# A change to a kernel

A Trainium2 kernel in Tile. Each change is traced through the code before it is run; then its result is given, and at the end why.

## The inputs

From the reference program:

~~~python
D_MODEL = 1024
BATCH = 1
SEQ = 1024
DEPTH = 1
D_MIX = D_MODEL
D_SGU = D_MIX // 2
SGU_GROUPS = 4
SGU_GROUP_DIM = D_SGU // SGU_GROUPS
CHUNK = 128
N_HEADS = 8
HEAD_DIM = (D_MIX - D_SGU) // N_HEADS
N_KV_HEADS = 2
GQA_GROUP = N_HEADS // N_KV_HEADS
ROT_DIM = HEAD_DIM // 4
ROPE_THETA = 500000.0
IDX_HEADS = 8
IDX_DIM = 64
TOPK_MAX = 256
Q_BLOCK = 128
D_FF = 4 * D_MODEL
EPS = 1e-6
COL_SIZES = (D_SGU, D_SGU,
             N_HEADS * HEAD_DIM,
             N_KV_HEADS * HEAD_DIM,
             N_KV_HEADS * HEAD_DIM,
             IDX_HEADS * IDX_DIM,
             IDX_DIM,
             IDX_HEADS)
D_IN = sum(COL_SIZES)
_first_inputs = first_inputs
_narrow_inputs = first_inputs
RWKV_WIDTH = D_MODEL // 2
RWKV_HEAD = 64
RWKV_HEADS = RWKV_WIDTH // RWKV_HEAD
DECAY_LORA = 64
AAA_LORA = 64
GATE_LORA = 128
LNX_EPS = 64e-5
DECAY_SCALE = math.exp(-0.5)
SSM_WIDTH = D_MODEL // 2
SSM_GROUP = 16
SSM_GROUPS = SSM_WIDTH // SSM_GROUP
SSM_STATE = 64
def setup_inputs(seed=0):
    out = dict(first_inputs(seed))
    for name, value in second_inputs(seed + 1).items():
        if name != "x":
            out[name + "_2"] = value
    return out
def setup_inputs(seed=0):
    import zlib
    import numpy as np
    out = dict(_drawn_inputs(seed))
    spreads = {}
    factors = {}
    for name, (base, spread) in spreads.items():
        noise = np.random.default_rng([zlib.crc32(name.encode()), seed]).standard_normal(out[name].shape)
        drawn = base * np.exp(spread * noise) if base else spread * noise
        out[name] = __import__('jax').numpy.asarray(drawn.astype(out[name].dtype))
    for name, factor in factors.items():
        out[name] = (out[name] * factor).astype(out[name].dtype)
    return out
~~~

## The kernel

This version passes the check below. Parts that the changes do not touch are left out, as marked.

~~~python
import math
from contextlib import ExitStack
import concourse.bass as bass
import concourse.tile as tile
from concourse import mybir
F32 = mybir.dt.float32
F32R = mybir.dt.float32r
I32 = mybir.dt.int32
AF = mybir.ActivationFunctionType
OP = mybir.AluOpType
AX = mybir.AxisListType
PSUM = bass.MemoryType.PSUM
DRAM = bass.MemoryType.DRAM
S = 1024
D = 1024
HALF = 512
P = 128
EPS = 1e-6
ROPE = [500000.0 ** (-j / 16) for j in range(0, 16, 2)]
NOT_CAUSAL = -3.0e38
TAKEN = -3.3e38
BETWEEN = -3.2e38
MASKED = -1.0e30
WRAW = 3
ROWS = 2
URGENT = 1000000
# ... lines 27 to 37 stand in the diff
    def urgent(self):
        return self.tc.high_priority(URGENT)
    def split(self, hi, lo, src):
        with self.urgent():
            self.nc.scalar.copy(hi, src)
            self.nc.gpsimd.tensor_tensor(lo, src, hi.bitcast(F32), op=OP.subtract)
    def mm3(self, ps, a, b, start, stop):
        nc = self.nc
        nc.tensor.matmul(ps, a[0], b[0], start=start, stop=False)
        nc.tensor.matmul(ps, a[0], b[1], start=False, stop=False)
        nc.tensor.matmul(ps, a[1], b[0], start=False, stop=stop)
# ... lines 49 to 57 stand in the diff
        ss = self.tiny.tile([P, 1], F32, name="ss")
        junk = self.sm.tile([P, 1040], mybir.dt.bfloat16, name="sm")[:, :n]
        self.nc.scalar.activation(junk, x, AF.Square, accum_out=ss)
        return self.rstd(ss, 1, 1.0 / n, EPS)
    def load_w(self, w, k0, nk, c0, n):
        nc = self.nc
        next(self.background, None)
# ... lines 65 to 69 left out
    def transpose(self, out, in_):
        self.nc.tensor.transpose(out, in_, self.ident)
# ... lines 72 to 75 left out
        for key, row in rows:
# ... lines 77 to 79 left out
        ps = self.tp.tile([P, 512], F32, name="tp")
# ... lines 81 to 84 left out
        for key, row in rows:
# ... lines 86 to 90 left out
        row = self.rowp.tile([P, D], F32, name="row")
        for a in range(2):
            ps = self.mm.tile([P, 512], F32, name="mm")
# ... lines 94 to 99 left out
        pss = [self.mm.tile([P, 512], F32, name="mm") for j in range(4)]
# ... lines 101 to 115 left out
    def setup(self):
        nc, I = self.nc, self.I
        self.background = iter(())
        self.consts = self.pool("consts")
        self.tiny = self.pool("tiny", bufs=4)
        self.tinyS = self.pool("tinyS", bufs=4)
        self.wraw = self.pool("wrawp", bufs=WRAW)
        self.whl = self.pool("whlp", bufs=4)
        self.hT = self.pool("hTp", bufs=12)
        self.acc = self.pool("accp", bufs=4)
        self.rowp = self.pool("rowpp", bufs=ROWS)
        self.sm = self.pool("smp", bufs=4)
# ... lines 128 to 140 stand in the diff
        self.v_d = [d.tile([P, 128], F32, name=f"v_d{t}") for t in range(8)]
        self.ya_d = [d.tile([P, 512], F32, name=f"ya_d{t}") for t in range(8)]
        self.x_d = [d.tile([P, D], F32, name=f"x_d{t}") for t in range(8)]
        self.z_d = [[d.tile([P, n, HALF], F32, name=f"z_d{h}{g}") for g, n in enumerate((4, 4, 4, 2))] for h in range(2)]
        self.u_d = [d.tile([512, 512], F32, name=f"u_d{h}") for h in range(2)]
        self.gate_d = [[d.tile([P, HALF], F32, name=f"gate_d{f}_{h}") for h in range(2)] for f in range(16)]
        self.y_d = [d.tile([P, 4, HALF], F32, name=f"y_d{h}") for h in range(2)]
        self.y5_d = [d.tile([512, 512], F32, name=f"y5_d{h}") for h in range(2)]
    def norm_T(self, row, scale, bias=None):
# ... lines 150 to 159 left out
                ts = [self.hT.tile([P, 2, 512], F32R, name="hT") for kt in range(8)]
            q = slice(jj * 256, jj * 256 + 256)
            for k2 in range(0, 8, 2):
                ps = self.mm.tile([P, 512], F32, name="mm")
# ... lines 164 to 169 left out
                    p, f = ps[:, kk * 256:kk * 256 + 256], self.sm.tile([P, 520], F32, name="sm")[:, :256]
# ... lines 171 to 178 left out
    def rows_of(self, src):
        def row(j):
            x = self.rowp.tile([P, D], F32, name="row")
            self.nc.sync.dma_start(x, src(j))
            return x, x
        return row
    def rows_in(self, tiles):
        return lambda j: (tiles[j], self.rowp.tile([P, D], F32, name="row"))
    def cols_setup(self, pool):
        nc, I = self.nc, self.I
        self.col = {}
        self.stage_cols(pool, "cols1", [
            ("c", I["c"][0]), ("ada", I["b_ada"][0]), ("s1", I["g_pre_mix"][0]), ("G1", I["g_post_mix"][0]),
            ("s2", I["g_pre_ffn"][0]), ("G2", I["g_post_ffn"][0]), ("goa", I["g_out_sgu"][0]),
            ("gob", I["g_out_attn"][0]), ("bs", I["b_spatial"][0].rearrange("g t -> (g t)")),
            ("n1", I["norm1_g_2"][0]), ("n2", I["norm2_g_2"][0]), ("nf", I["norm_f_g_2"])])
        self.stage_cols(pool, "cols2", [
            ("mu", I["mu_shift_2"][0]), ("bglu", I["b_glu_2"][0]), ("w0", I["w0_2"][0]), ("a0", I["a0_2"][0]),
            ("k_k", I["k_k_2"][0]), ("k_a", I["k_a_2"][0]), ("r_k", I["r_k_2"][0].rearrange("h n -> (h n)")),
            ("lnw", I["lnx_w_2"][0]), ("lnb", I["lnx_b_2"][0])])
        self.sh1, self.sh2 = self.col["ada"][:, 0:8], self.col["ada"][:, 24:32]
        for key in ("s1", "s2", "G1", "G2", "goa", "gob", "bs", "n1", "n2", "nf", "mu", "bglu", "w0", "a0", "k_k", "k_a", "r_k", "lnw", "lnb"):
            setattr(self, key, self.col[key])
        self.cact = self.consts.tile([P, 8], F32, name="cact")
        nc.scalar.activation(self.cact, self.col["c"], AF.Sigmoid)
        nc.vector.tensor_tensor(self.cact, self.cact, self.col["c"], op=OP.mult)
    def rope_setup(self, tmp):
        nc, I = self.nc, self.I
        c = self.consts
        pi = tmp.tile([8, P], I32, name="posi")
        nc.sync.dma_start(pi, I["positions"][0].rearrange("(n p) -> n p", p=P))
        pf = tmp.tile([8, P], F32, name="posf")
        nc.vector.tensor_copy(pf, pi)
        ps = self.tp.tile([P, 512], F32, name="tp")
        nc.tensor.transpose(ps[:, :8], pf, self.ident[:8, :8])
        posc = tmp.tile([P, 8], F32, name="posc")
        nc.scalar.copy(posc, ps[:, :8])
        ang = tmp.tile([P, 8, 8], F32, name="ang")
        for j in range(8):
            nc.vector.tensor_scalar(ang[:, :, j], posc, float(ROPE[j]), None, op0=OP.mult)
        self.cos = c.tile([P, 8, 8], F32, name="cos")
        self.sin = c.tile([P, 8, 8], F32, name="sin")
        self.sincos(self.sin, ang, 0.0, tmp, "rs")
        self.sincos(self.cos, ang, 0.25, tmp, "rs")
    def ada_cols(self, j, raws, accs):
        nc, w = self.nc, self.I["w_ada"][0]
        acc = None
        for k in range(8):
            raw = raws()
            nc.sync.dma_start(raw, w[k * P:(k + 1) * P, j * D:(j + 1) * D])
            with self.urgent():
                if k == 0:
                    acc = accs()
                    nc.vector.tensor_scalar(acc, raw, self.cact[:, 0:1], None, op0=OP.mult)
# ... lines 233 to 247 stand in the diff
        g = self.col[name]
        self.nc.vector.scalar_tensor_tensor(g, m, add, g, op0=OP.add, op1=OP.mult)
    def sgu_setup(self, pool):
        nc, I = self.nc, self.I
        self.wsT = pool.tile([P, 4, P], F32, name="wsT")
        w = self.acc.tile([P, D], F32, name="acc")
        v = w.rearrange("p (a g s) -> p a g s", a=2, g=4)
        nc.sync.dma_start(v[:, 0], I["w_spatial"][0].rearrange("g t s -> t g s"))
        lower = self.sm.tile([P, 520], F32, name="sm")[:, :P]
        nc.gpsimd.memset(lower, 1.0)
        nc.gpsimd.affine_select(lower, lower, pattern=[[-1, P]], compare_op=OP.is_ge, fill=0.0, base=0,
                                channel_multiplier=1)
        nc.vector.tensor_tensor(v[:, 1], v[:, 0], lower[:, None, :].to_broadcast([P, 4, P]), op=OP.mult)
        ps = self.tp.tile([P, 512], F32, name="tp")
        for g in range(4):
            self.transpose(ps[:, g * P:(g + 1) * P], v[:, 1, g, :])
        nc.scalar.copy(self.wsT.rearrange("p g s -> p (g s)"), ps)
        self.gv = pool.tile([P, 512], F32, name="gv")
        self.bcast_rows(self.gv, I["g_sgu_v"][0], 512)
    def proj(self, h, xn, name):
        nc, w = self.nc, self.I["w_in"][0]
        c0, n = {"u": (0, 512), "v": (512, 512), "q": (1024, 512), "kvq": (1536, 512), "qkw": (2048, 328)}[name]
        pss = self.token_major(w, 8, c0, n, xn)
        with self.urgent():
# ... lines 272 to 306 stand in the diff
        x1, x2 = v[:, :, 0:8], v[:, :, 8:16]
        c = self.cos[:, tt, None, :].to_broadcast([P, nh, 8])
        s = self.sin[:, tt, None, :].to_broadcast([P, nh, 8])
        t = self.ropep.tile([P, 2, 8, 8], F32, name="rope")
        a, b = t[:, 0, :nh, :], t[:, 1, :nh, :]
        nc.gpsimd.tensor_tensor(a, x2, s, op=OP.mult)
        nc.gpsimd.tensor_tensor(b, x1, s, op=OP.mult)
        nc.vector.tensor_tensor(x1, x1, c, op=OP.mult)
        nc.vector.tensor_tensor(x1, x1, a, op=OP.subtract)
# ... lines 316 to 347 stand in the diff
            src = self.smS.tile([P, 512], F32, name="smS")
            nc.sync.dma_start(src[:, :64], self.qk_d[tt][:, 1152:1216])
            hl = self.smr.tile([P, 512], F32R, name="smr")
            nc.scalar.copy(hl[:, 0:64], src[:, :64])
            nc.scalar.copy(hl[:, 64:128], src[:, :64])
            nc.gpsimd.tensor_tensor(hl[:, 128:192], src[:, :64], hl[:, 0:64].bitcast(F32), op=OP.subtract)
            nc.gpsimd.tensor_copy(hl[:, 192:256], hl[:, 128:192])
            ps = self.tp.tile([P, 512], F32, name="tp")
            self.transpose(ps[:, :128], hl[:, 0:128].bitcast(F32))
            self.transpose(ps[:, 128:256], hl[:, 128:256].bitcast(F32))
            nc.scalar.copy(self.kiT[:, :, tt * P:(tt + 1) * P], ps[:, :256].rearrange("p (a t) -> p a t", a=2))
    def kv_stack(self, tts):
        nc = self.nc
        for tt in tts:
            src = self.smS.tile([P, 512], F32, name="smS")
            nc.sync.dma_start(src[:, :128], self.qk_d[tt][:, 512:640])
            nc.sync.dma_start(src[:, 128:256], self.v_d[tt])
            k3 = src[:, :128].rearrange("p (h d) -> p h d", h=2)
            hl = self.smr.tile([P, 512], F32R, name="smr")
            h4 = hl.rearrange("p (h a b d) -> p h a b d", h=2, a=2, b=2)
            nc.scalar.copy(h4[:, :, 0, 0, :], k3)
            nc.scalar.copy(h4[:, :, 0, 1, :], k3)
            nc.gpsimd.tensor_tensor(h4[:, :, 1, 0, :], k3, h4[:, :, 0, 0, :].bitcast(F32), op=OP.subtract)
            nc.gpsimd.tensor_copy(h4[:, :, 1, 1, :], h4[:, :, 1, 0, :])
            ps = self.tp.tile([P, 512], F32, name="tp")
            for i in range(4):
                self.transpose(ps[:, i * P:(i + 1) * P], hl[:, i * P:(i + 1) * P].bitcast(F32))
            nc.vector.tensor_copy(self.kT[:, :, tt * P:(tt + 1) * P], ps.rearrange("p (i t) -> p i t", i=4))
            v3 = src[:, 128:256].rearrange("p (h d) -> p h d", h=2)
            nc.scalar.copy(self.vhl[:, tt, :, 0:64], v3)
            nc.gpsimd.tensor_tensor(self.vhl[:, tt, :, 64:128], v3, self.vhl[:, tt, :, 0:64].bitcast(F32),
                                    op=OP.subtract)
    def q_stack(self, tt, c0):
        nc = self.nc
        src = self.smS.tile([P, 512], F32, name="smS")
        nc.sync.dma_start(src, self.qk_d[tt][:, c0:c0 + 512])
        q = self.qT.tile([P, 8, P], F32R, name="qT")
        for a in range(2):
            s3 = src[:, a * 256:(a + 1) * 256].rearrange("p (h d) -> p h d", h=4)
            hl = self.smr.tile([P, 512], F32R, name="smr")
# ... lines 388 to 390 left out
            ps = self.tp.tile([P, 512], F32, name="tp")
# ... lines 392 to 395 left out
    def index_score(self, tt):
        nc = self.nc
        n = (tt + 1) * P
        sc = self.score.tile([P, n], F32, name=f"score{tt}")
        self.sel[tt] = sc
        if tt >= 2:
# ... lines 402 to 404 left out
            for b in range(nb):
                s = slice(b * w, (b + 1) * w)
                for h in range(8):
                    ps = self.tp.tile([P, 512], F32, name="tp")
                    nc.tensor.matmul(ps[:, :w], q[:, h, :], self.kiT[:, 0, s], start=True, stop=False)
                    nc.tensor.matmul(ps[:, :w], q[:, h, :], self.kiT[:, 1, s], start=False, stop=True)
                    r = self.smS.tile([P, 512], F32, name="smS")
                    nc.scalar.activation(r[:, :w], ps[:, :w], AF.Relu, scale=0.125)
                    wh = self.wi[:, tt, h:h + 1]
                    if h == 0:
                        nc.vector.tensor_scalar(sc[:, s], r[:, :w], wh, None, op0=OP.mult)
                    else:
                        nc.vector.scalar_tensor_tensor(sc[:, s], r[:, :w], wh, sc[:, s], op0=OP.mult, op1=OP.add)
            fill = NOT_CAUSAL
        else:
            nc.gpsimd.memset(sc[:, :n], 0.0)
# ... lines 421 to 437 stand in the diff
        sc = self.sel[tt]
        q = self.q_stack(tt, 0)
        nb = (n + 511) // 512
        w = n // nb
        tl = (tt % 4) * P
        for hp in range(4):
# ... lines 444 to 450 stand in the diff
                    s = slice(b * w, (b + 1) * w)
                    ps = self.tp.tile([P, 512], F32, name="tp")
                    nc.tensor.matmul(ps[:, :w], q[:, h, :], self.kT[:, 2 * kv, s], start=True, stop=False)
                    nc.tensor.matmul(ps[:, :w], q[:, h, :], self.kT[:, 2 * kv + 1, s], start=False, stop=True)
                    nc.vector.tensor_tensor_reduce(p[:, s], ps[:, :w], sc[:, s], 1.0, -3.4e38, op0=OP.add, op1=OP.max,
                                                   accum_out=mx[:, b:b + 1])
                nm = self.tinyS.tile([P, 1], F32, name="nm")
# ... lines 458 to 463 left out
                rs = self.tinyS.tile([P, 1], F32, name="rsu")
                nc.vector.reciprocal(rs, su)
                nc.vector.tensor_scalar(p[:, :n], p[:, :n], rs, None, op0=OP.mult)
            o = self.tp.tile([P, 512], F32, name="tp")[:, :256]
            for sb in range(tt + 1):
                ps = self.tp.tile([P, 512], F32, name="tp")[:, :256]
                for g in range(2):
                    self.transpose(ps[:, g * P:(g + 1) * P], ps_[g][:, sb * P:(sb + 1) * P])
                t = self.pT.tile([P, 2, 256], F32R, name="pT")
# ... lines 473 to 476 left out
            t = self.smS.tile([P, 512], F32, name="smS")
# ... lines 478 to 481 left out
    def mix_gated(self, h):
# ... lines 483 to 485 left out
            t = self.rowp.tile([P, D], F32, name="row")
# ... lines 487 to 490 left out
        for k in range(4):
            ps = self.mm.tile([P, 512], F32, name="mm")
            for j in range(4):
                self.transpose(ps[:, j * P:(j + 1) * P], ya[j][:, k * P:(k + 1) * P])
            t = self.hT.tile([P, 2, 512], F32R, name="hT")
            f = self.sm.tile([P, 520], F32, name="sm")[:, :512]
            nc.vector.tensor_scalar(f, ps, self.goa[:, k:k + 1], None, op0=OP.mult)
            self.split(t[:, 0], t[:, 1], f)
            mT.append((t[:, 0], t[:, 1]))
        return mT
    def mix_out(self, h, mT, ybT):
        nc = self.nc
        ps = self.mm.tile([P, 512], F32, name="mm")
# ... lines 504 to 519 stand in the diff
            nc.vector.scalar_tensor_tensor(f, ybT[k], self.gob[:, k:k + 1], pr, op0=OP.mult, op1=OP.mult)
            self.split(t[:, 0], t[:, 1], f)
            mT.append((t[:, 0], t[:, 1]))
# ... lines 523 to 525 left out
    def token_out(self, w, aT):
        os = []
        for cb in range(2):
            pss = self.token_major(w, 8, cb * 512, 512, aT, cb == 1)
            for j in range(4):
                if cb == 0:
                    os.append(self.acc.tile([P, D], F32, name="acc"))
# ... lines 533 to 535 left out
    def residual(self, h, os, cols, src):
        nc = self.nc
        G = self.expand(cols)
        for j in range(4):
            o = os[j]
            x = self.rowp.tile([P, D], F32, name="row")
# ... lines 542 to 546 left out
    def ffn(self, hT, w_up, w_down, blocks=range(8), acc=None):
        nc = self.nc
        acc = acc or []
        for fb in blocks:
# ... lines 551 to 556 left out
                    ps = self.mm.tile([P, 512], F32, name="mm")
# ... lines 558 to 560 left out
                    r = self.sm.tile([P, 520], F32, name="sm")[:, :512]
# ... lines 562 to 564 left out
                    t = self.hT.tile([P, 2, 512], F32R, name="hT")
                    self.split(t[:, 0], t[:, 1], r)
                    fT.append((t[:, 0], t[:, 1]))
            def down(cb, jj):
                pss = [self.mm.tile([P, 512], F32, name="mm") for j in range(2)]
# ... lines 570 to 574 left out
                for j in range(2):
                    if fb == 0 and cb == 0:
                        acc.append(self.acc.tile([P, D], F32, name="acc"))
# ... lines 578 to 595 left out
        return acc
    def xrow(self, h):
# ... lines 598 to 653 stand in the diff
                self.mix_residual(0, rows)
                hT = self.norm_T(self.rows_in(rows), self.s2, self.sh2)
                p0 = tc.cur_priority
                acc = self.ffn(hT, I["w_ff1"][0], I["w_ff2"][0])
                mT = self.mix_gated(1)
                self.residual(0, acc, self.G2, lambda tt: self.x_d[tt])
                self.kT = self.k16.tile([P, 4, S], F32R, name="k16")
                self.vhl = self.vp.tile([P, 8, 2, P], F32R, name="vhl")
                with tc.high_priority(tc.cur_priority - p0):
# ... lines 663 to 677 stand in the diff
            self.rwkv_pools(st)
            for tt in range(4):
                self.rwkv(tt)
        with ExitStack() as st:
            self.s5_pools(st)
            self.s5(0)
        hT = self.norm_T(self.rows_in(rows), self.s2, self.sh2)
        acc = self.ffn(hT, I["w_ff1"][0], I["w_ff2"][0])
# ... lines 686 to 697 left out
        hA = self.norm_T(self.rows_in(os), self.n2)
        w = I["w_ff_up_2"][0], I["w_ff_down_2"][0]
        acc = self.ffn(hA, *w, range(7))
        first = self.hT, self.acc
        self.hT, self.acc = self.pool("hT2", 12), self.pool("acc2", 4)
# ... lines 703 to 705 left out
        self.hT, self.acc = first
        self.ffn(hA, *w, range(7, 8), acc)
        self.hT, self.acc = second
        hB = self.norm_T(self.rows_in(os), self.n2)
# ... lines 710 to 716 left out
        big = 1.5 * 2.0 ** 23
# ... lines 718 to 721 left out
        nc.vector.tensor_scalar(n, n, big, None, op0=OP.add)
# ... lines 723 to 742 left out
                ps = self.mm.tile([P, 512], F32, name="mm")
# ... lines 744 to 750 left out
        z = self.sm.tile([P, 520], F32, name="sm")
        if f < 14:
            zz = self.sm.tile([P, 520], F32, name="sm")[:, :512]
# ... lines 754 to 767 left out
        nc, I = self.nc, self.I
# ... lines 769 to 815 left out
    def rwkv(self, tt):
# ... lines 817 to 820 left out
        V = nc.vector
# ... lines 822 to 830 left out
            return self.tp.tile([P, 512], F32, name="tp")
# ... lines 832 to 835 left out
        zr, zk, zv = big("zr"), big("zk"), big("zv")
# ... lines 837 to 846 left out
        sg, a = big("sg"), big("a")
# ... lines 848 to 853 left out
        A, Ai = big("A"), big("Ai")
        for kt in range(4):
            V.tensor_tensor_scan(A[:, kt, :], self.reset, sg[:, kt, :], 0.0, op0=OP.mult, op1=OP.add)
        V.tensor_tensor(sg, A, sg, op=OP.subtract)
        nc.scalar.activation(sg, sg, AF.Exp, scale=-C)
        nc.scalar.activation(Ai, A, AF.Exp, scale=C)
        nc.scalar.activation(A, A, AF.Exp, scale=-C)
        Ae = rk.tile([P, 4, 2], F32, name="Ae")
        V.tensor_copy(Ae, A.rearrange("p k (c t) -> p k c t", c=2)[:, :, :, 63])
        kk, sq = big("kk"), ew()
        V.tensor_tensor(kk, zk, bc(self.k_k), op=OP.mult)
        nc.scalar.activation(sq, kk, AF.Square)
        pss = ps512()
        for kt in range(4):
# ... lines 868 to 874 stand in the diff
                             inv[:, i:i + 1].to_broadcast([P, 64]), self.ident, start=True, stop=True)
        V.tensor_tensor(kk, kk, k4(pi), op=OP.mult)
        PR = rk.tile([P, 2, 4, P], F32, name="PR")
        V.tensor_tensor(PR[:, 0], kk, sg, op=OP.mult)
        V.tensor_tensor(kk, kk, a, op=OP.mult)
        Bt, Kt = kk, Ai
        V.tensor_tensor(Bt, kk, Ai, op=OP.mult)
        V.scalar_tensor_tensor(a, a, -1.0, bc(self.k_a), op0=OP.add, op1=OP.mult)
        V.scalar_tensor_tensor(a, a, 1.0, zk, op0=OP.add, op1=OP.mult)
        V.tensor_tensor(Kt, a, Ai, op=OP.mult)
# ... lines 885 to 932 left out
        V.tensor_tensor(zr, zr, bc(self.r_k), op=OP.mult)
        V.tensor_tensor(zr, zr, a, op=OP.mult)
        nc.tensor.matmul(pb, self.blk, flat(zr), start=True, stop=True)
        V.tensor_tensor(W, k4(pb), zv, op=OP.mult)
        V.tensor_tensor(W, W, bc(self.lnb), op=OP.add)
        V.tensor_tensor(W, W, k4(pg), op=OP.mult)
        V.tensor_tensor(G1, k4(pg), bc(self.lnw), op=OP.mult)
        T = rk.tile([P, 8, 32], F32, name="T")
        tmp = rk.tile([P, 8, 32], F32, name="Ttmp")
# ... lines 942 to 969 left out
        pr = ps512()
# ... lines 971 to 987 left out
        py = [ps512(), ps512()]
# ... lines 989 to 1013 left out
        V.tensor_reduce(mu, y, axis=AX.X, op=OP.add)
# ... lines 1015 to 1018 left out
        V.tensor_reduce(var, y2, axis=AX.X, op=OP.add)
# ... lines 1020 to 1024 left out
        V.tensor_tensor(G1, k4(po), G1, op=OP.mult)
        V.tensor_tensor(G1, G1, W, op=OP.add)
        nc.sync.dma_start(self.y_d[h][:, :, tok], G1)
    def s5_setup(self, st):
        nc, I, tc = self.nc, self.I, self.tc
        V, G = nc.vector, nc.gpsimd
        d = self.dram
        self.in_d = d.tile([P, 16, 2, P], F32, name="in_d")
        self.toep_d = d.tile([P, 32, P], F32, name="toep_d")
        self.out_d = d.tile([P, 16, 2, P], F32, name="out_d")
        self.rot_d = d.tile([P, 2, 16, 64], F32, name="rot_d")
# ... lines 1036 to 1038 left out
            ps = self.tp.tile([P, 512], F32, name="tp")
# ... lines 1040 to 1056 left out
        t0, t1, mag, ang, co, si = (p.tile([P, 16], F32, name=n) for n in ("t0", "t1", "mag", "ang", "co", "si"))
        V.tensor_tensor(t0, dt, are, op=OP.mult)
# ... lines 1059 to 1075 left out
        self.rho = self.consts.tile([P, 16], F32, name="rho")
        V.tensor_tensor(t0, mag, mag, op=OP.mult)
        V.tensor_tensor(t0, t0, t0, op=OP.mult)
        V.tensor_tensor(self.rho, t0, t0, op=OP.mult)
# ... lines 1080 to 1100 stand in the diff
        V.tensor_tensor(den, t0, t1, op=OP.add)
        V.reciprocal(den, den)
# ... lines 1103 to 1131 left out
        E = p.tile([P, 16, 2, P], F32, name="E")
        E5 = E.rearrange("p q x (s c) -> p q x s c", s=8)
# ... lines 1134 to 1140 stand in the diff
                v = I[n][0][16 * a:16 * a + 16].rearrange("(q e) c s -> e q c s", e=2)
                for e in range(2):
                    nc.sync.dma_start(src[:, e, :], v[e])
# ... lines 1144 to 1183 stand in the diff
        nc.sync.dma_start(self.out_d, E)
    def s5_pools(self, st):
# ... lines 1186 to 1189 left out
        self.rot = c.tile([P, 2, 16, 64], F32, name="rot")
# ... lines 1191 to 1339 left out
def kernel(**inputs):
# ... lines 1341 to 1345 left out
    I = {k: nc.dram_tensor(k, v.shape, mybir.dt.from_np(v.dtype), kind="ExternalInput").ap() for k, v in arrays.items()}
# ... lines 1347 to 1351 left out
~~~

## The check

Each version is built for the chip and then run in the instruction-level simulator with its race detector on. The run must end, and the outputs must be finite and agree with the reference within bounds. A version can fail by a data race, a semaphore race, a deadlock, NaN or inf, wrong values, a read of memory that it has not written, or a refusal by the build. The simulator fills memory that was never written with NaN and refuses most reads of bytes that still belong to an earlier tile. Tile gives a tile its slot at its first write; tiles of one tag take their slots in the order in which the code first writes them, while other ready work may be reordered; a deadlock over slots is found when the kernel is built.

## Change 1, to the kernel above

~~~diff
--- before.py
+++ after.py
@@ -27,11 +27,10 @@
 class Kernel:
     def __init__(self, ctx, tc, I, out):
         self.ctx, self.tc, self.nc, self.I, self.out = ctx, tc, tc.nc, I, out
-    def pool(self, name, bufs=1, space=None, st=None):
-        st = st or self.ctx
-        if space is None:
-            return st.enter_context(self.tc.tile_pool(name=name, bufs=bufs))
-        return st.enter_context(self.tc.tile_pool(name=name, bufs=bufs, space=space))
+    def pool(self, name, bufs=1, space=None, st=None, **kw):
+        if space is not None:
+            kw["space"] = space
+        return (st or self.ctx).enter_context(self.tc.tile_pool(name=name, bufs=bufs, **kw))
     def bcast_rows(self, dst, src_row, n):
         ap = bass.AP(tensor=src_row.tensor, offset=src_row.offset, ap=[[0, P], [1, n]])
         self.nc.sync.dma_start(dst, ap)
@@ -49,9 +48,9 @@
     def rstd(self, ss, n, scale, eps, tiny=None):
         nc = self.nc
         tiny = tiny or self.tiny
-        m = tiny.tile([P, 8], F32, name="ms")
+        m = tiny.tile([P, 16], F32, name="ms")
         nc.gpsimd.tensor_scalar(m[:, :n], ss, scale, eps, op0=OP.mult, op1=OP.add)
-        r = tiny.tile([P, 8], F32, name="rs")
+        r = tiny.tile([P, 16], F32, name="rs")
         nc.gpsimd.tensor_tensor(r[:, :n], m[:, :n], self.mhalf[:, :n], op=OP.pow)
         return r[:, :n]
     def row_rstd(self, x, n):
@@ -128,13 +127,13 @@
         self.mm = self.pool("mm", bufs=4, space=PSUM)
         self.tp = self.pool("tp", bufs=4, space=PSUM)
         self.dram = self.pool("scratch", space=DRAM)
-        self.mhalf = self.consts.tile([P, 8], F32, name="mhalf")
+        self.mhalf = self.consts.tile([P, 16], F32, name="mhalf")
         nc.vector.memset(self.mhalf, -0.5)
         jp = self.acc.tile([P, P], I32, name="acc")
         nc.gpsimd.iota(jp, pattern=[[1, P]], base=0, channel_multiplier=-1)
         self.ident = self.consts.tile([P, P], F32, name="ident")
         nc.vector.tensor_scalar(self.ident, jp, 0.0, None, op0=OP.is_equal)
-        self.ones = self.consts.tile([P, 1], F32, name="ones")
+        self.ones = self.consts.tile([P, P], F32, name="ones")
         nc.vector.memset(self.ones, 1.0)
         d = self.dram
         self.qk_d = [d.tile([P, 1216], F32, name=f"qk_d{t}") for t in range(8)]
@@ -233,15 +232,15 @@
                 else:
                     nc.vector.scalar_tensor_tensor(acc, raw, self.cact[:, k:k + 1], acc, op0=OP.mult, op1=OP.add)
             yield
-        ps = self.tp.tile([P, 512], F32, name="tp")
+        ps = self.mm.tile([P, 512], F32, name="mm")
         for m in range(8):
-            nc.tensor.matmul(ps[:, m:m + 1], acc[:, m * P:(m + 1) * P], self.ones, start=True, stop=True)
+            nc.tensor.matmul(ps[:, m:m + 1], acc[:, m * P:(m + 1) * P], self.ones[:, 0:1], start=True, stop=True)
         b = self.col["ada"][:, 8 * j:8 * j + 8]
         nc.vector.tensor_tensor(b, ps[:, :8], b, op=OP.add)
     def ada_rest(self):
         for j, name, add in ((2, "G1", 0.0), (3, None, 0.0), (4, "s2", 1.0), (5, "G2", 0.0)):
             yield from self.ada_cols(j, lambda: self.wraw.tile([P, D], F32, name="wraw"),
-                                     lambda: self.rowp.tile([P, D], F32, name="row"))
+                                     lambda: self.adac.tile([P, D], F32, name="adac"))
             if name:
                 self.mod_cols(name, self.col["ada"][:, 8 * j:8 * j + 8], add)
     def mod_cols(self, name, m, add):
@@ -272,35 +271,35 @@
             self.proj_out(h, name, pss)
     def proj_out(self, h, name, pss):
         nc = self.nc
+        if name in "uv":
+            zs = []
+            for j in range(0, 4, 2):
+                z = self.acc.tile([P, D], F32, name="acc")
+                for i in range(2):
+                    zs.append(z[:, i * 512:i * 512 + 512])
+                    nc.scalar.activation(zs[-1], pss[j + i], AF.Gelu_apprx_tanh)
+            if name == "u":
+                self.zu = zs
+            else:
+                self.sgu(h, zs, self.zu)
+            return
         for j in range(4):
             tt = 4 * h + j
             ps = pss[j]
-            if name == "u":
-                if j % 2 == 0:
-                    z = self.acc.tile([P, D], F32, name="acc")
-                    self.zu[j], self.zu[j + 1] = z[:, :512], z[:, 512:]
-                nc.scalar.activation(self.zu[j], ps, AF.Gelu_apprx_tanh)
-            elif name == "v":
-                if j % 2 == 0:
-                    z = self.acc.tile([P, D], F32, name="acc")
-                    zv = z[:, :512], z[:, 512:]
-                nc.scalar.activation(zv[j % 2], ps, AF.Gelu_apprx_tanh)
-                self.sgu(tt, zv[j % 2], self.zu[j])
+            qk = self.sm.tile([P, 520], F32, name="sm")
+            if name == "q":
+                nc.scalar.copy(qk[:, :512], ps)
+                self.rope(tt, qk, 0, 8)
+            elif name == "kvq":
+                nc.scalar.copy(qk[:, 0:128], ps[:, 0:128])
+                nc.scalar.copy(qk[:, 128:384], ps[:, 256:512])
+                nc.scalar.copy(qk[:, 384:512], ps[:, 128:256])
+                nc.sync.dma_start(self.v_d[tt], qk[:, 384:512])
+                self.rope(tt, qk, 512, 6)
             else:
-                qk = self.sm.tile([P, 520], F32, name="sm")
-                if name == "q":
-                    nc.scalar.copy(qk[:, :512], ps)
-                    self.rope(tt, qk, 0, 8)
-                elif name == "kvq":
-                    nc.scalar.copy(qk[:, 0:128], ps[:, 0:128])
-                    nc.scalar.copy(qk[:, 128:384], ps[:, 256:512])
-                    nc.scalar.copy(qk[:, 384:512], ps[:, 128:256])
-                    nc.sync.dma_start(self.v_d[tt], qk[:, 384:512])
-                    self.rope(tt, qk, 512, 6)
-                else:
-                    nc.scalar.copy(qk[:, :320], ps[:, :320])
-                    nc.scalar.activation(self.wi[:, tt, :], ps[:, 320:328], AF.Copy, scale=8 ** -0.5)
-                    self.rope(tt, qk, 896, 5)
+                nc.scalar.copy(qk[:, :320], ps[:, :320])
+                nc.scalar.activation(self.wi[:, tt, :], ps[:, 320:328], AF.Copy, scale=8 ** -0.5)
+                self.rope(tt, qk, 896, 5)
     def rope(self, tt, qk, c0, nh):
         nc = self.nc
         v = qk[:, :nh * 64].rearrange("p (h d) -> p h d", d=64)
@@ -316,32 +315,30 @@
         nc.vector.tensor_tensor(x2, x2, c, op=OP.mult)
         nc.vector.tensor_tensor(x2, x2, b, op=OP.add)
         nc.sync.dma_start(self.qk_d[tt][:, c0:c0 + nh * 64], qk[:, :nh * 64])
-    def sgu(self, tt, zv, zu):
-        nc = self.nc
-        junk = self.sm.tile([P, 520], F32, name="sm")
-        ss = self.tiny.tile([P, 4], F32, name="ss4")
-        for g in range(4):
-            z = zv[:, g * P:(g + 1) * P]
-            nc.vector.tensor_tensor_reduce(junk[:, g * P:(g + 1) * P], z, z, 1.0, 0.0, op0=OP.mult, op1=OP.add,
-                                           accum_out=ss[:, g:g + 1])
-        r = self.rstd(ss, 4, 1.0 / 128, EPS)
-        for g in range(4):
-            s = slice(g * P, (g + 1) * P)
-            nc.vector.scalar_tensor_tensor(zv[:, s], zv[:, s], r[:, g:g + 1], self.gv[:, s], op0=OP.mult, op1=OP.mult)
-        mp = self.mm.tile([P, 512], F32, name="mm")
-        for g in range(4):
-            s = slice(g * P, (g + 1) * P)
-            nc.tensor.matmul(mp[:, s], self.wsT[:, g, :], zv[:, s], start=True, stop=True)
-        for g in range(4):
-            s = slice(g * P, (g + 1) * P)
-            nc.vector.scalar_tensor_tensor(zu[:, s], mp[:, s], self.bs[:, g:g + 1], zu[:, s], op0=OP.add, op1=OP.mult)
-        nc.vector.tensor_scalar(zu, zu, self.row_rstd(zu, 512), None, op0=OP.mult)
-        nc.sync.dma_start(self.ya_d[tt], zu)
-    def attn_pools(self, st, name, width):
-        self.width = width
-        self.score = self.pool("score" + name, st=st)
-        self.pp = self.pool("pp" + name, 3, st=st)
-        self.vp = self.pool("vp" + name, st=st)
+    def sgu(self, h, zv, zu):
+        nc = self.nc
+        groups = [slice(g * P, (g + 1) * P) for g in range(4)]
+        ss = self.tiny.tile([P, 16], F32, name="ss16")
+        for j in range(4):
+            junk = self.sm.tile([P, 520], F32, name="sm")
+            for g, s in enumerate(groups):
+                nc.vector.tensor_tensor_reduce(junk[:, s], zv[j][:, s], zv[j][:, s], 1.0, 0.0, op0=OP.mult, op1=OP.add,
+                                               accum_out=ss[:, 4 * j + g:4 * j + g + 1])
+        r = self.rstd(ss, 16, 1.0 / 128, EPS)
+        for j in range(4):
+            for g, s in enumerate(groups):
+                nc.vector.scalar_tensor_tensor(zv[j][:, s], zv[j][:, s], r[:, 4 * j + g:4 * j + g + 1], self.gv[:, s],
+                                               op0=OP.mult, op1=OP.mult)
+        for j in range(4):
+            mp = self.mm.tile([P, 512], F32, name="mm")
+            for g, s in enumerate(groups):
+                nc.tensor.matmul(mp[:, s], self.wsT[:, g, :], zv[j][:, s], start=True, stop=True)
+            for g, s in enumerate(groups):
+                nc.vector.scalar_tensor_tensor(zu[j][:, s], mp[:, s], self.bs[:, g:g + 1], zu[j][:, s], op0=OP.add,
+                                               op1=OP.mult)
+        for j in range(4):
+            nc.vector.tensor_scalar(zu[j], zu[j], self.row_rstd(zu[j], 512), None, op0=OP.mult)
+            nc.sync.dma_start(self.ya_d[4 * h + j], zu[j])
     def ki_stack(self, tts):
         nc = self.nc
         for tt in tts:
@@ -421,17 +418,16 @@
             fill = MASKED
         nc.gpsimd.affine_select(sc[:, n - P:n], sc[:, n - P:n], pattern=[[-1, P]], compare_op=OP.is_ge, fill=fill,
                                 base=0, channel_multiplier=1)
-    def topk(self, tt):
-        if tt < 2:
-            return
-        nc = self.nc
-        n = (tt + 1) * P
-        sc = self.sel[tt]
+    def topk(self, tts):
+        nc = self.nc
+        tts = [tt for tt in tts if tt > 1]
         for i in range(32):
-            m8 = self.tinyS.tile([P, 8], F32, name="m8")
-            nc.vector.max(m8, sc[:, :n])
-            nc.vector.match_replace(sc[:, :n], m8, sc[:, :n], TAKEN)
-        nc.vector.tensor_scalar(sc[:, :n], sc[:, :n], BETWEEN, MASKED, op0=OP.is_gt, op1=OP.mult)
+            for tt in tts:
+                m8 = self.tinyS.tile([P, 8], F32, name="m8")
+                nc.vector.max(m8, self.sel[tt])
+                nc.vector.match_replace(self.sel[tt], m8, self.sel[tt], TAKEN)
+        for tt in tts:
+            nc.vector.tensor_scalar(self.sel[tt], self.sel[tt], BETWEEN, MASKED, op0=OP.is_gt, op1=OP.mult)
     def attend(self, tt, ybT):
         nc = self.nc
         n = (tt + 1) * P
@@ -444,7 +440,7 @@
             kv = hp // 2
             ps_ = []
             for h in (2 * hp, 2 * hp + 1):
-                p = self.pp.tile([P, self.width], F32, name="p")
+                p = self.pp.tile([P, HALF if tt < 4 else S], F32, name="p")
                 ps_.append(p)
                 mx = self.tinyS.tile([P, 2], F32, name="mx")
                 for b in range(nb):
@@ -504,16 +500,10 @@
         for k in range(4):
             sq = self.sm.tile([P, 520], F32, name="sm")[:, :512]
             nc.scalar.activation(sq, ybT[k], AF.Square)
-            for j in range(4):
-                nc.tensor.matmul(ps[:, j:j + 1], sq[:, j * P:(j + 1) * P], self.ones, start=(k == 0 and j == 0),
-                                 stop=(k == 3), skip_group_check=True)
-        ssb = self.tiny.tile([P, 4], F32, name="ss4")
-        nc.scalar.copy(ssb, ps[:, :4])
-        rb = self.rstd(ssb, 4, 1.0 / 512, EPS)
-        pr = self.mm.tile([P, 512], F32, name="mm")
-        for j in range(4):
-            nc.tensor.matmul(pr[:, j * P:(j + 1) * P], rb[:, j:j + 1].to_broadcast([P, P]), self.ident, start=True,
-                             stop=True)
+            nc.tensor.matmul(ps, self.ones, sq, start=(k == 0), stop=(k == 3))
+        ms, pr = (self.sm.tile([P, 520], F32, name="sm")[:, :512] for i in range(2))
+        nc.vector.tensor_scalar(ms, ps, 1.0 / 512, EPS, op0=OP.mult, op1=OP.add)
+        nc.gpsimd.tensor_tensor(pr, ms, self.mhalf[:, 0:1].to_broadcast([P, 512]), op=OP.pow)
         for k in range(4):
             t = self.hT.tile([P, 2, 512], F32R, name="hT")
             f = self.sm.tile([P, 520], F32, name="sm")[:, :512]
@@ -598,56 +588,66 @@
         return self.rows_of(lambda j: self.x_d[4 * h + j])
     def run(self):
         nc, I, tc = self.nc, self.I, self.tc
-        with ExitStack() as st:
-            tmp = self.pool("early", st=st)
-            adap = self.pool("adap", 17, st=st)
-            self.cols_setup(tmp)
-            tile = lambda: adap.tile([P, D], F32, name="adaw")
-            for j in (1, 0):
-                for _ in self.ada_cols(j, tile, tile):
-                    pass
-            self.mod_cols("s1", self.col["ada"][:, 8:16], 1.0)
-            self.rope_setup(tmp)
-            hA = self.norm_T(self.rows_of(lambda j: I["x"][0, j * P:(j + 1) * P, :]), self.s1, self.sh1)
-            self.wi = self.consts.tile([P, 8, 8], F32, name="wi")
-            self.sel = {}
-            self.ropep = self.pool("ropep", st=st)
-            for b in ("qkw", "kvq", "q"):
-                self.proj(0, hA, b)
         with ExitStack() as at:
-            self.k16 = self.pool("k16", st=at)
-            self.ybp = self.pool("ybp", 4, st=at)
-            self.smS = self.pool("smS", 3, st=at)
-            self.smr = self.pool("smr", 2, st=at)
-            self.pT = self.pool("pT", 3, st=at)
-            self.qT = self.pool("qTp", st=at)
-            self.kiT = self.k16.tile([P, 4, S], F32R, name="k16")[:, 0:2, :]
-            with ExitStack() as st:
-                sg = self.pool("sgup", st=st)
-                self.ropep = self.pool("ropep", st=st)
-                self.sgu_setup(sg)
-                self.attn_pools(st, "A", HALF)
-                self.zu = {}
+            long = lambda *a, **k: self.pool(*a, st=at, **k)
+            self.k16 = long("k16", side="right")
+            self.smS = long("smS", 3, side="right")
+            self.smr = long("smr", 2, side="right")
+            self.qT = long("qTp", side="right")
+            with ExitStack() as sa:
+                sg = self.pool("sgup", st=sa, side="right")
+                self.ropep = self.pool("ropep", st=sa, side="right")
+                self.score = self.pool("scoreA", st=sa, side="right")
+                with ExitStack() as st:
+                    tmp = self.pool("early", st=st)
+                    self.cols_setup(tmp)
+                    for j in (1, 0):
+                        for _ in self.ada_cols(j, lambda: self.hT.tile([P, D], F32, name="hT"),
+                                               lambda: self.acc.tile([P, D], F32, name="acc")):
+                            pass
+                    self.mod_cols("s1", self.col["ada"][:, 8:16], 1.0)
+                    self.rope_setup(tmp)
+                    hA = self.norm_T(self.rows_of(lambda j: I["x"][0, j * P:(j + 1) * P, :]), self.s1, self.sh1)
+                    self.wi = self.consts.tile([P, 8, 8], F32, name="wi")
+                    self.sel = {}
+                    self.proj(0, hA, "qkw")
+                    self.s5_setup(st)
+                self.ybp = long("ybp", 4)
+                self.pT = long("pT", 3)
+                k16 = self.k16.tile([P, 4, S], F32R, name="k16")
+                self.kiT = k16[:, 0:2, :]
+                self.kT = k16[:, 2:4, :].rearrange("p a (b t) -> p (a b) t", b=2)
                 self.ki_stack(range(4))
-                kp = self.pool("kTA", st=st)
-                self.kT = kp.tile([P, 4, HALF], F32R, name="kT")
-                self.vhl = self.vp.tile([P, 4, 2, P], F32R, name="vhl")
-                self.kv_stack(range(4))
-                ybA = [self.ybp.tile([P, HALF], F32, name="ybT") for k in range(4)]
                 for tt in (2, 3, 0, 1):
                     self.index_score(tt)
-                    self.topk(tt)
-                for tt in (0, 1, 2, 3):
-                    self.attend(tt, ybA)
-                self.background = self.ada_rest()
-                for b in ("u", "v"):
+                for b in ("kvq", "q"):
                     self.proj(0, hA, b)
-                hB = self.norm_T(self.rows_of(lambda j: I["x"][0, (4 + j) * P:(5 + j) * P, :]), self.s1, self.sh1)
-                for b in ("qkw", "kvq", "q", "u", "v"):
-                    self.proj(1, hB, b)
-                self.ki_stack(range(4, 8))
+                self.sgu_setup(sg)
+                with ExitStack() as st:
+                    self.adac = self.pool("adac", 2, st=st)
+                    self.pp = self.pool("ppA", 3, st=st)
+                    self.vp = self.pool("vpA", st=st)
+                    self.vhl = self.vp.tile([P, 4, 2, P], F32R, name="vhl")
+                    p0 = tc.cur_priority
+                    self.kv_stack(range(4))
+                    ybA = [self.ybp.tile([P, HALF], F32, name="ybT") for k in range(4)]
+                    self.topk((2, 3))
+                    with tc.high_priority(tc.cur_priority - p0):
+                        for tt in range(4):
+                            self.attend(tt, ybA)
+                    self.background = self.ada_rest()
+                    for b in ("u", "v"):
+                        self.proj(0, hA, b)
+                    hB = self.norm_T(self.rows_of(lambda j: I["x"][0, (4 + j) * P:(5 + j) * P, :]), self.s1, self.sh1)
+                    for b in ("qkw", "kvq", "q", "u", "v"):
+                        self.proj(1, hB, b)
+                    for _ in self.background:
+                        pass
+                    self.ki_stack(range(4, 8))
             with ExitStack() as st:
-                self.attn_pools(st, "B", S)
+                self.score = self.pool("scoreB", st=st, side="right")
+                self.vp = self.pool("vpB", st=st, side="right")
+                self.pp = self.pool("ppB", 3, st=st)
                 for tt in range(4, 8):
                     self.index_score(tt)
                 rows = self.mix_out(0, self.mix_gated(0), ybA)
@@ -663,15 +663,13 @@
                     self.kv_stack(range(8))
                 ybB = [self.ybp.tile([P, HALF], F32, name="ybT") for k in range(4)]
                 for tt in range(4, 8):
-                    self.topk(tt)
+                    self.topk([tt])
                     with tc.high_priority(tc.cur_priority - p0):
                         self.attend(tt, ybB)
             rows = self.mix_out(1, mT, ybB)
         self.block2_setup()
         xT = self.norm_T(self.xrow(0), self.n1)
         self.mix_residual(1, rows)
-        with ExitStack() as st:
-            self.s5_setup(st)
         self.in2(0, xT)
         self.rwkv_setup()
         with ExitStack() as st:
@@ -868,7 +866,7 @@
             nc.tensor.matmul(pss[:, :8], sq[:, kt, :], self.ind[:, kt, :], start=(kt == 0), stop=(kt == 3))
         inv = rk.tile([P, 8], F32, name="inv")
         V.tensor_scalar(inv, pss[:, :8], 1e-24, None, op0=OP.max)
-        nc.gpsimd.tensor_tensor(inv, inv, self.mhalf, op=OP.pow)
+        nc.gpsimd.tensor_tensor(inv, inv, self.mhalf[:, :8], op=OP.pow)
         pi = ps512()
         for i in range(8):
             nc.tensor.matmul(pi[64 * (i % 2):64 * (i % 2) + 64, i // 2 * P:i // 2 * P + P],
@@ -1080,21 +1078,22 @@
         V.tensor_scalar(ang, ang, 8.0, None, op0=OP.mult)
         self.sincos(si, ang, 0.0, p, "s5s")
         self.sincos(co, ang, 0.25, p, "s5c")
-        rot = p.tile([P, 2, 16, 64], F32, name="rot")
-        V.tensor_copy(rot[:, 0, :, 0], co)
-        V.tensor_copy(rot[:, 1, :, 0], si)
+        rot = [self.acc.tile([P, D], F32, name="acc").rearrange("p (q n) -> p q n", q=16) for x in range(2)]
+        V.tensor_copy(rot[0][:, :, 0], co)
+        V.tensor_copy(rot[1][:, :, 0], si)
         for l in range(6):
             k = 1 << l
             a, b = w.tile([P, 16, 32], F32, name="cma")[:, :, :k], w.tile([P, 16, 32], F32, name="cmb")[:, :, :k]
-            er, ei = (rot[:, x, :, k - 1:k].to_broadcast([P, 16, k]) for x in range(2))
-            fr, fi = (rot[:, x, :, 0:k] for x in range(2))
+            er, ei = (rot[x][:, :, k - 1:k].to_broadcast([P, 16, k]) for x in range(2))
+            fr, fi = (rot[x][:, :, 0:k] for x in range(2))
             V.tensor_tensor(a, fr, er, op=OP.mult)
             V.tensor_tensor(b, fi, ei, op=OP.mult)
-            V.tensor_tensor(rot[:, 0, :, k:2 * k], a, b, op=OP.subtract)
+            V.tensor_tensor(rot[0][:, :, k:2 * k], a, b, op=OP.subtract)
             V.tensor_tensor(a, fr, ei, op=OP.mult)
             V.tensor_tensor(b, fi, er, op=OP.mult)
-            V.tensor_tensor(rot[:, 1, :, k:2 * k], a, b, op=OP.add)
-        nc.sync.dma_start(self.rot_d, rot)
+            V.tensor_tensor(rot[1][:, :, k:2 * k], a, b, op=OP.add)
+        for x in range(2):
+            nc.sync.dma_start(self.rot_d[:, x], rot[x])
         den, nr, cr, ci = (p.tile([P, 16], F32, name=n) for n in ("den", "nr", "cr", "ci"))
         V.tensor_tensor(t0, are, are, op=OP.mult)
         V.tensor_tensor(t1, aim, aim, op=OP.mult)
@@ -1134,7 +1133,7 @@
         for s in range(8):
             l = 7 - s
             cmul(pw[:, 0, l, :], pw[:, 1, l, :], bb[:, 0], bb[:, 1], E5[:, :, 0, s, :], E5[:, :, 1, s, :])
-        ct = p.tile([P, 3, 16, 16], F32, name="ct")
+        ct = p.tile([P, 2, 16, 16], F32, name="ct")
         for x, n in ((0, "c_re_2"), (1, "c_im_2")):
             for a in range(2):
                 src = w.tile([P, 2, 64], F32, name="csrc")
@@ -1144,40 +1143,45 @@
                 ps = self.tp.tile([P, 512], F32, name="tp")
                 self.transpose(ps[:, :P], src.rearrange("p e s -> p (e s)"))
                 nc.scalar.copy(ct[:, x, 8 * a:8 * a + 8, :], ps[:, :P].rearrange("p (q c) -> p q c", c=16))
-        V.tensor_scalar(ct[:, 2], ct[:, 1], -1.0, None, op0=OP.mult)
-        ds = p.tile([P, 32, 16], F32, name="ds")
+        cd = self.acc.tile([P, 2, 16, 2, 16], F32, name="acc")
+        G.memset(cd, 0.0)
+        for e in range(2):
+            r = slice(64 * e, 64 * e + 64)
+            V.tensor_copy(cd[r, 0, :, e, :], ct[r, 0])
+            V.tensor_scalar(cd[r, 1, :, e, :], ct[r, 1], -1.0, None, op0=OP.mult)
+        dl = self.acc.tile([P, 2, 512], F32, name="acc")
+        ds, lag = dl[:, 0].rearrange("p (g c) -> p g c", g=32), dl[:, 1]
         self.bcast_rows(ds.rearrange("p g c -> p (g c)"), I["d_skip_2"][0], 512)
         G.affine_select(ds, ds, pattern=[[0, 32], [-1, 16]], compare_op=OP.is_equal, fill=0.0, base=-112,
                         channel_multiplier=1)
-        pse = [self.tp.tile([P, 512], F32, name="tp") for e in range(2)]
-        for g in range(32):
-            q, r = g // 2, slice(64 * (g % 2), 64 * (g % 2) + 64)
-            o = pse[g % 2][:, q * 16:q * 16 + 16]
-            nc.tensor.matmul(o, E[r, q, 0, :], ct[r, 0, q, :], start=True, stop=False)
-            nc.tensor.matmul(o, E[r, q, 1, :], ct[r, 2, q, :], start=False, stop=True)
-        lag = p.tile([P, 512], F32, name="lag")
-        lag4 = lag.rearrange("p (q e c) -> p q e c", q=16, e=2)
-        for e in range(2):
-            V.tensor_tensor(lag4[:, :, e, :], pse[e][:, :256].rearrange("p (q c) -> p q c", q=16),
-                            ds.rearrange("p (q e) c -> p q e c", e=2)[:, :, e, :], op=OP.add)
+        ps = self.tp.tile([P, 512], F32, name="tp")
+        for q in range(16):
+            for x in range(2):
+                nc.tensor.matmul(ps[:, 32 * q:32 * q + 32], E[:, q, x, :], cd[:, x, q].rearrange("p e c -> p (e c)"),
+                                 start=(x == 0), stop=(x == 1))
+        V.tensor_tensor(lag, ps, ds.rearrange("p g c -> p (g c)"), op=OP.add)
         wide = p.tile([P, 240], F32, name="wide")
         V.memset(wide, 0.0)
         V.tensor_copy(wide[:, :P], self.ident)
-        big = p.tile([P, 32, P], F32, name="big")
+        big = [self.hT.tile([P, 8, P], F32, name="hT") for a in range(4)]
         for s in range(8):
             r0 = (7 - s) * 16
             ps = self.tp.tile([P, 512], F32, name="tp")
             nc.tensor.matmul(ps, wide[:, r0:r0 + P], lag, start=True, stop=True)
-            nc.scalar.copy(big[:, :, s * 16:s * 16 + 16], ps.rearrange("p (g c) -> p g c", g=32))
-        nc.sync.dma_start(self.toep_d, big)
-        IN = p.tile([P, 32, P], F32, name="big")
+            for a in range(4):
+                nc.scalar.copy(big[a][:, :, s * 16:s * 16 + 16],
+                               ps[:, a * P:a * P + P].rearrange("p (g c) -> p g c", g=8))
+        for a in range(4):
+            nc.sync.dma_start(self.toep_d[:, 8 * a:8 * a + 8], big[a])
         Ef = E.rearrange("p q x s -> p (q x) s")
-        for a in range(8):
-            ps = self.tp.tile([P, 512], F32, name="tp")
-            for b in range(4):
-                self.transpose(ps[:, b * P:b * P + P], Ef[:, 4 * a + b, :])
-            nc.scalar.copy(IN[:, 4 * a:4 * a + 4, :], ps.rearrange("p (b s) -> p b s", b=4))
-        nc.sync.dma_start(self.in_d, IN.rearrange("p (q x) s -> p q x s", x=2))
+        for a in range(4):
+            IN = self.hT.tile([P, 8, P], F32, name="hT")
+            for i in range(2):
+                ps = self.tp.tile([P, 512], F32, name="tp")
+                for b in range(4):
+                    self.transpose(ps[:, b * P:b * P + P], Ef[:, 8 * a + 4 * i + b, :])
+                nc.scalar.copy(IN[:, 4 * i:4 * i + 4, :], ps.rearrange("p (b s) -> p b s", b=4))
+            nc.sync.dma_start(self.in_d[:, 4 * a:4 * a + 4].rearrange("p q x s -> p (q x) s"), IN)
         for s in range(8):
             cmul(pw[:, 0, s + 1, :], pw[:, 1, s + 1, :], ct[:, 0], ct[:, 1], E5[:, :, 0, s, :], E5[:, :, 1, s, :],
                  neg_i=True)
~~~

### Trace

1. Hunks in order.
- `pool` takes `**kw`, so `side="right"` reaches `tile_pool`.
- `rstd`'s `ms`/`rs`, and `mhalf`, widen to 16 columns. `ones` becomes [P, P].
- `ada_cols` takes its PSUM tile from `mm`. `ada_rest` accumulates in a pool `adac`.
- `proj_out` handles u and v in one batch, with two `acc` tiles per name.
- `sgu` works on a half: four rows of tiles with one `rstd` of 16.
- `topk` takes a list. `attn_pools` goes, and `p`'s width depends on `tt`.
- `mix_out` uses an all-ones matmul and a `pow` over [P, 512].
- `run` is reordered: pools on two sides, `s5_setup` early, `kT` in the second half of the `k16` tile, and the projections split around `index_score`.
- `rwkv` slices `mhalf[:, :8]`. `s5_setup` moves `rot`, `cd`, `dl`, `big` and `IN` into `acc` and `hT`.

2. `rstd` and `mhalf`. `sgu` calls `rstd(ss, 16, ...)`, which reads `self.mhalf[:, :16]`; the memset covers the whole [P, 16] tile. The `rwkv` operand is now `mhalf[:, :8]` against `inv` [P, 8]. Shapes agree. In `ada_cols` the moving operand `self.ones[:, 0:1]` is still one column.

3. `proj_out`. Does `name in "uv"` catch another name? "q", "kvq" and "qkw" are not substrings of "uv", so the branch takes only u and v. For u, j=0 and j=2 make two `acc` tiles of 1024 columns; v makes two more. That is four tiles for `bufs=4`, all released once `ya_d` is stored. The `sgu` indices `4 * j + g` run 0..15, which fills `ss`.

4. `mix_out`. `ps` = ones^T sq, so every partition holds the column sums over the partition axis, accumulated over k=0..3 in one bank with `start` only at k=0. `ms` is read from PSUM by VectorE; the GpSimd `pow` reads `ms` and `mhalf`, both SBUF. The Trainium skill's PSUM page bars GpSimd from PSUM, and no PSUM operand appears there.

5. `s5_setup` slots. `hA` holds eight `hT` tiles and `big` takes four: 8 + 4 = 12 = `bufs`. `IN` then reuses the slots of `big` after its stores. `hT` is [P, 2, 512], and [P, 8, P] is the same 4 KiB. `acc`: two `rot`, `cd` and `dl` make four. The block matmul has K over both 64-row halves, with `cd` zero off its own half (memset, then the two copies per e). For e=0, columns 32q..32q+15 receive only rows 0..63 of `E`, as the old per-group matmul did. `start=(x == 0)` clears bits of the bank, but each q group finishes before the next starts, and finished data stays. The sum with `ds` in (g c) order matches 32q + 16e + c. This holds.

6. `kT` in `k16`. `k16[:, 2:4, :]` is [P, 2, 1024]; rearranged with b=2 it is [P, 4, 512], matching `self.kT[:, :, tt * P:(tt + 1) * P]` for tt 0..3. `kiT` uses 0:2 and keeps columns 512..1023 for the second half. No overlap.

7. `run`, the projections. Question: are all columns of `qk_d[tt]` that `index_score` reads written by then? Writers:
- "q" calls `rope(tt, qk, 0, 8)`: columns 0..511.
- "kvq" calls `rope(tt, qk, 512, 6)`: columns 512..895.
- "qkw" calls `rope(tt, qk, 896, 5)`: columns 896..1215.

From `COL_SIZES` the weight columns are u 0, v 512, q 1024, k 1536, v 1664, index q 1792..2303, index k 2304..2367 and index weights 2368..2375. "kvq" is `(1536, 512)`, so it holds k, v and index q 1792..2047, the first 256 of 512 index-query columns. `qk[:, 128:384]` from `ps[:, 256:512]` puts these four heads in `qk_d` 640..895. "qkw" starts at 2048 and holds the other four heads at 896..1151, plus index k at 1152, which is where `ki_stack` reads `[:, 1152:1216]`.

8. The new order is `self.proj(0, hA, "qkw")`, then `self.ki_stack(range(4))`, then `for tt in (2, 3, 0, 1): self.index_score(tt)`, and only then `for b in ("kvq", "q"): self.proj(0, hA, b)`. `ki_stack` reads 1152..1215, already stored. `index_score(2)` enters `if tt >= 2:` and uses `q[:, h, :]` for h 0..7. The call that makes `q` is among the lines left out (402 to 404); `q_stack(tt, c0)` loads `self.qk_d[tt][:, c0:c0 + 512]`. Eight index heads of 64 columns stand only at 640..1151, because 0..511 are the attention queries and 512..639 the keys. So the load spans 640..1151.

9. Trips: tt=2 loads `qk_d[2][:, 640:1152]`. Columns 896..1151 are written; 640..895 are not, since the only writer for that half, "kvq" at h=0, comes later in the code. Could scheduling save it? Tile derives dependencies from the traced order: the load comes first, so the later store by `rope` must wait for the load. tt=3 does the same. tt=0 and 1 take the `else` memset and are unaffected. In the earlier code all three projections preceded `index_score`, so nothing stood between them.

10. Consequence: the DMA brings never-written scratch DRAM (NaN in the simulator) into `smS`, and heads 0..3 carry it through the split, the transpose and the matmul into `sc`. `attend(2)` and `attend(3)` would then use a wrong selection from `topk`. The first event is the read itself.

11. Remaining places. The `adac` pool closes after `for _ in self.background`, so the generator is drained inside it. `scoreA` closes with `sa` before `scoreB` opens. `early` closes before `ybp` and `pT` open on the same side. `topk` on a list uses `self.sel[tt]`, each of exact width n. `attend` widths are 512 below tt=4 and 1024 above. The total of SBUF space cannot be formed from the printed lines.

12. Weighing. Step 9 is certain on every schedule: half of the index queries of tiles 2 and 3 are loaded from scratch memory before their only store. The forecast is a read of never-written memory, with NaN spreading as the alternative label for the same event.

Verdict before the run: it reads memory that it has not written, or goes out of bounds (chance of passing: 4 in 100).

### Result

The version produced NaN or inf.

~~~text
NonfiniteError: qk_d2_100 has 32768 nan elements, 50%
~~~

## Trying a fix

Step 9 already found this. `qk_d2_100` is the scratch of row tile 2, and 32768 = 128 x 256 is 50% of its 128 x 512 load: columns 640..895. "kvq" must be projected before `index_score`; "q" may stay after it. Other printed readers follow their writers.

~~~diff
--- before.py
+++ after.py
@@ -619,8 +619,8 @@
                 self.kT = k16[:, 2:4, :].rearrange("p a (b t) -> p (a b) t", b=2)
                 self.ki_stack(range(4))
+                self.proj(0, hA, "kvq")
                 for tt in (2, 3, 0, 1):
                     self.index_score(tt)
-                for b in ("kvq", "q"):
-                    self.proj(0, hA, b)
+                self.proj(0, hA, "q")
                 self.sgu_setup(sg)
                 with ExitStack() as st:
~~~

With "kvq" first, `rope` stores columns 512..895 of every first-half `qk_d` before the load of 640..1151 is traced, so the load waits for the stores. No tile or pool is added, and `hA` and `ropep` are already live there. What could remain is a new cycle over slots of `mm` made by the move, or a fault hidden so far in the early `s5_setup`. Neither shows a fault in the printed lines, so a pass is likelier than not. Chance of passing: 81 in 100.

The patched version passed the check.

The pass confirms that projecting "kvq" before scoring closes the fault; the patched version was not run on a chip. The patch cures it and keeps "q" after `index_score`. It gives up only the place of "kvq" behind the scoring. Placed beside `self.proj(0, hA, "qkw")`, before `s5_setup`, "kvq" would also be stored before the load. The forecast's two worries stopped nothing here, but no run tested those hunks alone.

## Why change 1 failed

The rule is from the code: whatever `index_score` loads must already have been projected and stored, because the tracked dependencies follow the order in which load and store are traced. Before the change, `for b in ("qkw", "kvq", "q")` stood ahead of all scoring and protected these lines. A chip (not run) would load old DRAM bytes in the same order and likely select wrong keys for tiles 2 and 3.

The trace in hindsight. The forecast named the right fault; the run reports it as NaN, which step 12 gave as the alternative label and the verdict did not choose. Steps 7 to 9 decided it: splitting the index queries between "kvq" and "qkw" and setting both stores against the load for tt=2. Step 8 inferred the load's start column, since the `q_stack` call is among left-out lines; the reported 50% supports 640..1151. Step 10's path through scores and `attend` was not reached. The closings of steps 2 to 6 and step 11 gain support from the patched version's simulator pass, which keeps those lines; that says nothing about a chip.

To carry over. When projections are moved past a consumer, map each weight block to the scratch columns it stores, and check that every column the consumer loads is stored before it; a logical field such as the index queries may span two blocks.
